# A change to a kernel

A Trainium2 kernel in raw Bass. Each change is traced through the code before it is run; then its result is given, and at the end why.

## The inputs

From the reference program:

~~~python
D_MODEL = 1024
BATCH = 1
SEQ = 256
DEPTH = 2
D_MIX = D_MODEL
D_GROUP = D_MIX // 4
HEAD_DIM = 64
RET_HEADS = D_GROUP // HEAD_DIM
ML_HEADS = D_GROUP // HEAD_DIM
CHUNK = 128
S5_CH = 16
S5_GROUPS = D_GROUP // S5_CH
S5_STATE = 64
HY_ORDER = 2
HY_EMB = 33
HY_BANDS = (HY_EMB - 1) // 2
HY_FFN = 64
HY_FAST_DECAY = 0.3
HY_SLOW_DECAY = 1.5
HY_TARGET = 1e-2
SHORT_CONV = 3
D_FF = 2816
N_EXPERTS = 8
TOP_K = 2
D_FF_EXPERT = 3584
ROPE_BASE = 10000.0
EPS = 1e-5
DN_ALPHA = (2 * DEPTH) ** 0.25
DN_BETA = (8 * DEPTH) ** -0.25
N_DENSE = (DEPTH + 1) // 2
N_MOE = DEPTH // 2
RET_COLS = 4 * D_GROUP
S5_COLS = D_GROUP
HY_COLS = (HY_ORDER + 1) * D_GROUP
ML_COLS = 4 * D_GROUP + 4 * ML_HEADS
D_IN = RET_COLS + S5_COLS + HY_COLS + ML_COLS
kernel_name = "hybrid_parallel_heads_encoder"
~~~

The reference program's inputs, by name, type and shape:

~~~text
x: float32 [1, 256, 1024]
ln_in_w: float32 [1024]
ln_in_b: float32 [1024]
w_in: float32 [2, 1024, 3088]
w_out: float32 [2, 1024, 1024]
ret_gn_w: float32 [2, 256]
s5_a_re: float32 [2, 2, 16, 64]
s5_a_im: float32 [2, 2, 16, 64]
s5_log_dt: float32 [2, 2, 16]
s5_b_re: float32 [2, 16, 64, 16]
s5_b_im: float32 [2, 16, 64, 16]
s5_c_re: float32 [2, 2, 16, 16, 64]
s5_c_im: float32 [2, 2, 16, 16, 64]
s5_d: float32 [2, 256]
s5_w_glu: float32 [2, 256, 256]
hy_conv_w: float32 [2, 3, 768]
hy_conv_b: float32 [2, 768]
hy_w1: float32 [2, 33, 64]
hy_b1: float32 [2, 64]
hy_w2: float32 [2, 64, 64]
hy_b2: float32 [2, 64]
hy_w3: float32 [2, 64, 1024]
hy_freq: float32 [2, 64]
hy_bias: float32 [2, 2, 256]
ml_conv_w: float32 [2, 3, 512]
ml_conv_b: float32 [2, 512]
ml_gate_b: float32 [2, 4, 4]
ml_gn_w: float32 [2, 256]
ln1_w: float32 [2, 1024]
ln1_b: float32 [2, 1024]
ln2_w: float32 [2, 1024]
ln2_b: float32 [2, 1024]
ffn_w1: float32 [1, 1024, 2816]
ffn_w3: float32 [1, 1024, 2816]
ffn_w2: float32 [1, 2816, 1024]
moe_router: float32 [1, 1024, 8]
moe_w1: float32 [1, 8, 1024, 3584]
moe_w3: float32 [1, 8, 1024, 3584]
moe_w2: float32 [1, 8, 3584, 1024]
~~~

## The kernel

This version passes the check below. Parts that the changes do not touch are left out, as marked.

~~~python
import math
from contextlib import ExitStack
import numpy as np
import concourse.bass as bass
from concourse import mybir
F32 = mybir.dt.float32
F32R = mybir.dt.float32r
I32 = mybir.dt.int32
ALU = mybir.AluOpType
ACT = mybir.ActivationFunctionType
AX = mybir.AxisListType
P = 128
D = 1024
L = 256
TT = L // P
KT = D // P
DEPTH = 2
# ... lines 18 to 25 left out
EPS = 1e-5
ALPHA = (2 * DEPTH) ** 0.25
# ... lines 28 to 30 left out
SLOTS = 4
# ... lines 32 to 34 left out
HS = KT // 2
UPW = 2 * KT * FC
# ... lines 37 to 39 left out
MOE_SLOTS = (2, 3, 0, 1)
# ... lines 41 to 45 left out
WIN_LOADS = ((0, (0, 3)), (1, (8, 9)), (2, (10, 11)), (1, (1, 2)), (2, (6, 7)), (0, (4, 5)))
WOUT_LOADS = ((1, 2), (2, 7))
OUT_ORDER = (3, 2, 0, 1)
TILES = ((0, 1), (1, 0), (0, 1), (1, 0), (0, 1))
# ... lines 50 to 70 left out
def trunk(nc, x, ln, const, par, w_in, w_out, ffn, moe, tab, out):
    ctx = ExitStack()
    with ctx:
        place_of = {}
        def sb(name, shape, dt=F32):
            tensor = ctx.enter_context(nc.sbuf_tensor(name, shape, dt))
            place_of[name] = nc.sbuf_base - 4 * math.prod(shape[1:])
            assert name in ("lead", "over") or place_of[name] % (4 * LINE) == 128
            return tensor
        def sem(name):
            return ctx.enter_context(nc.semaphore(name))
# ... lines 82 to 85 left out
        ring = [sb(f"ring{i}", [P, SLOT]) for i in range(SLOTS)]
        h = sb("h", [P, TT, D])
        lnb = sb("lnb", [P, 2 * D])
        cst = sb("cst", [P, CONST_W])
        pr = sb("pr", [P, PAR_W])
        hT = sb("hT", [P, KT, L])
        ret = sb("ret", [P, 2048])
        vo = sb("vo", [P, -(-TT * VO // LINE) * LINE])
        uT = sb("uT", [P, 2, L])
        cv = sb("cv", [P, 10, L])
# ... lines 96 to 108 stand in the diff
        ex_w2_hi = [over_sb(f"ex_w2_hi{i}", a, 0, [P, 2 * D]) for i, a in enumerate(("spec", "hT"))]
        ex_mid = [over_sb("ex_mid_hi", "cv", 2048, [P, 2, L]), over_sb("ex_mid_lo", "uT", 0, [P, 2, L])]
        assert UPW <= CONST["rot_c"][0] and 2 * KT * P <= PAR["gate_w"][0]
        ex_up_hi = over_sb("ex_up_hi", "cst", 0, [P, KT, 2 * FC])
        assert all(place_of[f"ring{i}"] == place_of["ring0"] + 4 * i * SLOT for i in range(SLOTS))
        win = [nc.alloc_sbuf_tensor_at(f"win{i}", [P, MIX], F32, offset=place_of["ring0"] + 4 * i * MIX)
               for i in range(3)]
        ring_lo = [over_sb(f"ring_lo{i}", f"ring{i}", 0, [P, SLOT]) for i in range(SLOTS)]
        ex_x = [[over_sb(f"ex_x{i}_{n}", a, q * KT * P, [P, KT, P]) for q, n in enumerate(("hi", "lo"))]
# ... lines 118 to 124 left out
        place = [over_sb(f"place{i}", "sc", 1536 + i * 256, [P, L]) for i in range(2)]
        bank = [ctx.enter_context(nc.psum_tensor(f"bank{i}", [P, 512], F32)) for i in range(8)]
# ... lines 127 to 166 left out
        def s5_table(i):
            src = ring[3][:, i * 1024:(i + 1) * 1024] if i < 6 else ring[2][:, (i - 2) * 1024:(i - 1) * 1024]
# ... lines 169 to 188 left out
        def sm(a, n):
            return small[:, a:a + n]
        mv = sm(0, 4).rearrange("p (t s) -> p t s", t=2)
        bst = sm(4, 24).rearrange("p (t c s) -> p t c s", t=2, c=2)
        var, rstd = sm(28, 2), sm(30, 2)
        hmean, hvar, hrstd = sm(32, 8), sm(40, 8), sm(48, 8)
        gts = sm(56, 32).rearrange("p (t g) -> p t g", t=2)
        colsb = sm(88, 32)
        emm, den, rden = sm(120, 16), sm(136, 16), sm(152, 16)
# ... lines 198 to 203 stand in the diff
        cmp1 = vo[:, 192:320].rearrange("p (t a b) -> p t a b", t=2, a=8)
        cmp2 = vo[:, 320:448].rearrange("p (t a b) -> p t a b", t=2, a=8)
        rt1 = vo[:, 448:456]
        sil = [sc[:, i * 256:(i + 1) * 256] for i in range(2)]
        mid = sc[:, 512:768]
        alpha_id = sc[:, 768:768 + P]
        acc = ret[:, :].rearrange("p (t d) -> p t d", t=2)
        o = spec[:, :, :, :].rearrange("p s t n -> p s (t n)")
        LAST = ((0, 0), (1, 0), (0, 1), (1, 1))
        LAST_BANK = (6, 7, 4, 5)
        s_id, s_cst, s_par, s_ln = sem("identity_in"), sem("const_in"), sem("params_in"), sem("ln_in")
        s_x = [sem(f"x_in{t}") for t in range(TT)]
# ... lines 216 to 219 left out
        up_in = [sem(f"ex_up_loaded{i}") for i in range(SLOTS)]
        w2_in = [sem(f"ex_w2_loaded{i}") for i in range(SLOTS)]
# ... lines 222 to 227 stand in the diff
            sem("filt_mm"), sem("filt_reduced"), sem("filt_sin"), sem("filt_raw"), sem("filt_windowed"),
            sem("filt_squared"), sem("filt_norm_sum"), sem("filt_norm_sqrt"), sem("filt_plus_minus"),
# ... lines 230 to 234 left out
        pj, u_ev, cv_c, cv_ev, rot_ev, vg_ev, vo_ev, gate_ev, silqk = (
            sem("proj_psum"), sem("u_evac"), sem("conv_centre"), sem("conv_done"), sem("rotary_done"),
            sem("ret_vg_ready"), sem("ml_vo_ready"), sem("gates_ready"), sem("ml_qk_ready"))
        z_tr, z_tm, z_sp, z_pr, z_iv, z_out = (
            sem("hy_z_transposed"), sem("hy_z_tm"), sem("hy_spec_psum"), sem("hy_product"),
            sem("hy_inverse"), sem("hy_z_ready"))
        r_tr, r_qk, r_s, r_st, r_o = (
# ... lines 242 to 253 left out
        d_x, d_uh, d_ul, d_up, d_sil, d_pr, d_mh, d_mid, d_wh, d_dn = (
# ... lines 255 to 257 left out
        q_res = sem("residual_scaled")
# ... lines 259 to 264 left out
        e_p, e_g, e_xg, e_tm, e_t, e_sil, e_mid, e_dn, e_y, e_sc, e_acc = (
# ... lines 266 to 298 left out
        def _(sp):
# ... lines 300 to 304 left out
            def load_win(l, j):
                b, _ = win_use(l, j)
                if j >= 3:
                    before = WIN_LOADS[{3: 1, 4: 2, 5: 0}[j]] if j < 6 else WIN_LOADS[j - 3]
                    sp.wait_ge(pj, 12 * l + POS[before[1][1]] + 1)
                src = w_in[l, j] if j < 6 else w_out[l, j - 6]
                sp.dma_start(win[b][:, :], src).then_inc(win_in[b], 16)
            def load_up(c, chunk):
                s = MOE_SLOTS[c % SLOTS]
                sp.dma_start(ring[s][:, 0:UPW], chunk[:, 0:UPW]).then_inc(up_in[s], 16)
# ... lines 315 to 320 left out
            def load_ln(n):
# ... lines 322 to 326 left out
                elif n:
                    sp.wait_ge(h_ready, 2 * n)
                sp.dma_start(ln_home(n), ln[n]).then_inc(s_ln, 16)
            for t in range(TT):
                sp.dma_start(h[:, t, :], x[t * P:(t + 1) * P, :]).then_inc(s_x[t], 16)
# ... lines 332 to 346 left out
            sp.wait_ge(n_tr, 2)
            load_ln(1)
# ... lines 349 to 355 stand in the diff
            sp.wait_ge(freed, 9)
            load_win(1, 0)
# ... lines 358 to 377 left out
            sp.wait_ge(mix_ready, 8)
# ... lines 379 to 407 left out
            for c in range(2):
                sp.wait_ge(o_ready, 2 + c)
                part = slice(c * 512, (c + 1) * 512)
                sp.dma_start(out[P:2 * P, part], o[:, 1, part]).then_inc(s_out, 16)
            sp.wait_ge(s_out, 16 * 3)
        @block.gpsimd
        def _(po):
            nc.gpsimd.memset(mhalf, -0.5).then_inc(init, 1)
            po.wait_ge(init, 1)
            for n in range(NLN):
# ... lines 418 to 432 left out
                for i, t in enumerate(TILES[n]):
                    po.wait_ge(ln_var, 2 * n + i + 1)
                    nc.gpsimd.tensor_tensor(rstd[:, t:t + 1], var[:, t:t + 1], mhalf[:, 0:1], ALU.pow
                                            ).then_inc(ln_rstd, 1)
        @block.tensor
        def _(pe):
            mm, tr = nc.tensor.matmul, nc.tensor.transpose
            def keep_busy(count, b):
                for _ in range(count):
                    mm(bank[b][:, 384:512], ident, ident, start=True, stop=True)
            def logits(i):
                t = TILES[3][i]
                rw = W("router").rearrange("p (k n) -> p k n", k=KT)
                for k in range(KT):
                    if k % HS == 0:
                        pe.wait_ge(ht_ready, 12 + 2 * i + k // HS + 1)
# ... lines 449 to 454 stand in the diff
                        keep_busy(6, 4)
                    elif n == 3 and i:
# ... lines 457 to 459 left out
                    pe.wait_ge(h_ready, 2 * n + i + 1)
                    for j in range(2):
                        for q in range(4):
                            k = 4 * j + q
                            ins = tr(bank[HT_BANK[n] + 2 * t + j][:, q * P:(q + 1) * P], h[:, t, k * P:(k + 1) * P],
                                     ident)
# ... lines 466 to 474 stand in the diff
                    pe.wait_ge(s_par, 16 * (l + 1))
                    pe.wait_ge(s_pos, 16)
                    mm(pb[0][0:64, 0:L], w1_feat, z_feat, start=True, stop=True).then_inc(f_mm, 1)
                elif k == 1:
                    pe.wait_ge(f_sin, 2 * l + 1)
                    mm(pb[1][0:64, 0:L], W("hy_w12", 64), fx[3], start=True, stop=True).then_inc(f_mm, 1)
# ... lines 481 to 509 left out
            def unit(l, i):
# ... lines 511 to 519 left out
                j, part = next((j, w[1].index(i)) for j, w in enumerate(WIN_LOADS) if i in w[1])
# ... lines 521 to 541 left out
                ins.then_inc(pj, 1)
            def hyena_transposes(l, n):
# ... lines 544 to 546 left out
                else:
                    pe.wait_ge(z_out, 2 * l + 1)
                for t in range(TT):
                    for c in range(2):
                        src = cv[:, c, t * P:(t + 1) * P]
# ... lines 552 to 587 left out
            def ret_scores(l, a):
# ... lines 589 to 592 left out
                if a >= 2:
                    pe.wait_ge(r_st, 4 * l + a - 1)
# ... lines 595 to 598 left out
            def ret_out(l, a):
                pe.wait_ge(r_st, 4 * l + a + 1)
# ... lines 601 to 625 left out
            def ml_scores(l, a):
                o = HD * (a % 2)
                if a == 0:
                    pe.wait_ge(silqk, 2 * l + 2)
                    pe.wait_ge(z_out, 2 * l + 2)
# ... lines 631 to 642 left out
            def ml_out(l, a):
                if a == 0:
# ... lines 645 to 647 left out
                    pe.wait_ge(r_st, 4 * l + 4)
# ... lines 649 to 671 left out
            def s5_y(l, i):
# ... lines 673 to 677 left out
                for n in range(4):
                    d, part = n // 2, n % 2
# ... lines 680 to 691 left out
            done = {}
            def out_product(l, group, b):
# ... lines 694 to 699 left out
                t, hf = b // 2, b % 2
# ... lines 701 to 715 left out
                if n == 3:
                    assert b == OUT_ORDER[sum(done[key] == 4 for key in done if key[0] == l) - 1]
                    ins.then_inc(mix_ready, 1)
# ... lines 719 to 892 left out
            def dense():
                NU = 2 * NC_FF
                def up(u):
                    for w in range(2):
# ... lines 897 to 905 stand in the diff
                    pe.wait_ge(d_mid, 2 * u + 2)
                    w2 = ff_w2 if u < NU - 1 else ff_w2_end
                    for t in range(TT):
                        for hf in range(2):
                            for n, (i, j) in enumerate(SPLIT):
                                ins = mm(bank[2 * t + hf][:, :], ff_mid[i][:, u % 2, t * P:(t + 1) * P],
                                         w2[j][:, hf * 512:(hf + 1) * 512], start=False,
# ... lines 913 to 915 left out
                    ins.then_inc(d_dn, 1)
                for u in range(NU):
# ... lines 918 to 923 stand in the diff
                for k in range(7, 11):
                    pre(1, k)
# ... lines 926 to 942 left out
            mm(bank[5][:, NE:2 * NE], K("before"), sel[:, 1, :], start=False, stop=True).then_inc(q_pos, 1)
            mm(bank[3][:, 0:NE], K("ones"), sel[:, 0, :], start=True, stop=False)
            mm(bank[3][:, 0:NE], K("ones"), sel[:, 1, :], start=False, stop=True).then_inc(q_pos, 1)
# ... lines 946 to 958 left out
            def placing(x):
                pe.wait_ge(e_xg, 4 * (x // 2) + 3)
                if x % 2:
                    pe.wait_ge(e_acc, 4 * (x - 1))
# ... lines 963 to 966 left out
            def scatter(x, q0):
# ... lines 968 to 971 left out
                for q in (q0, q0 + 1):
                    if q >= 2:
                        pe.wait_ge(e_acc, x * 4 + (q - 1))
# ... lines 975 to 978 left out
            def scatter_last(x):
                pe.wait_ge(e_t, x + 1)
                pe.wait_ge(e_acc, 4 * x)
                for (t, hf), b in zip(LAST, LAST_BANK):
                    pe.wait_ge(e_yl, x * 2 + hf + 1)
# ... lines 984 to 987 left out
            def up(g, carried):
                x, c = g // NC_E, g % NC_E
                b = bank[4 + g % 2]
                lo = ring_lo[MOE_SLOTS[g % SLOTS]][:, 0:UPW].rearrange("p (k n) -> p k n", k=KT)
# ... lines 992 to 1009 left out
            def down(g):
# ... lines 1011 to 1017 left out
                lo = ring_lo[MOE_SLOTS[g % SLOTS]]
# ... lines 1019 to 1034 left out
            def all_experts(b):
# ... lines 1036 to 1039 left out
                for i in range(CH):
# ... lines 1041 to 1052 left out
                    elif x < x0 + NE - 1:
                        if c == 7:
                            pe.wait_ge(e_acc, 4 * x)
# ... lines 1056 to 1063 left out
            crowded = pe.value_load(over[0:1, 0:1], min_val=0, max_val=1)
            with pe.If(crowded == 1):
                all_experts(1)
# ... lines 1067 to 1082 stand in the diff
                            bank[HT_BANK[n] + 2 * t + j][:, :].rearrange("p (q n) -> p q n", q=4), ACT.Copy
                            ).then_inc(ht_ready, 1)
# ... lines 1085 to 1090 left out
            def pre(l, k):
# ... lines 1092 to 1095 left out
                elif k in (3, 5):
                    t = (k - 3) // 2
                    ac.wait_ge(f_win, 4 * l + 2 * t + 2)
                    act(fsq[t], filt[:, t], ACT.Square).then_inc(f_sq, 1)
# ... lines 1100 to 1102 left out
                elif k == 11:
                    act(s5v[5], s5v[3], ACT.Abs).then_inc(ach, 1)
                    act(s5v[6], s5v[3], ACT.Sin, scale=TURN).then_inc(c_exp, 1)
                    ac.wait_ge(ach, l + 1)
                    ac.wait_ge(s_pos, 16)
                    act(s5v[7], s5v[5], ACT.Sin, scale=-TURN, bias=K("halfpi")).then_inc(c_exp, 1)
                elif 13 <= k < 21:
# ... lines 1110 to 1119 left out
                    act(b[:, 1], tfr, ACT.Sin, scale=TURN).then_inc(t_tab, 1)
                    act(b[:, 0], tfr, ACT.Abs).then_inc(t_tab, 1)
                    ac.wait_ge(t_tab, 3 * v + 2)
                    act(b[:, 0], b[:, 0], ACT.Sin, scale=-TURN, bias=K("halfpi")).then_inc(t_tab, 1)
# ... lines 1124 to 1126 left out
            def take_unit(l, i):
                b = bank[UNIT_BANK[POS[i]]]
                ac.wait_ge(pj, 12 * l + POS[i] + 1)
                if i == 0:
                    act(uT[:, :, :], b[:, :].rearrange("p (t n) -> p t n", t=2), ACT.Copy).then_inc(u_ev, 1)
                elif i < 6:
                    for q in range(2):
                        t = 2 * (i - 1) + q
                        act(cv[:, t, :], b[:, q * L:(q + 1) * L], ACT.Identity,
                            scale=conv_w[:, t, 1:2], bias=conv_w[:, t, 3:4]).then_inc(cv_c, 1)
# ... lines 1137 to 1148 left out
            def hyena(l, n):
                u = 2 * l + n
                ac.wait_ge(z_tr, u + 1)
                act(sc[:, 0:512], bank[0][:, :], ACT.Copy).then_inc(z_tm, 1)
# ... lines 1153 to 1158 left out
            def ret_qk(l):
                for half in range(2):
                    ac.wait_ge(r_tr, 2 * l + half + 1)
                    act(qkT[:, 2 * half:2 * half + 2, :], bank[4 + half][:, :].rearrange("p (q n) -> p q n", q=2),
                        ACT.Copy).then_inc(r_qk, 1)
            def ml_gates(l, j):
                ac.wait_ge(m_gt, 2 * l + j + 1)
                ac.wait_ge(b_y, 8 * l + 2)
                act(g4[:, 2 * j:2 * j + 2, :], bank[4][0:H, :].rearrange("p (k n) -> p k n", k=2),
                    ACT.Copy).then_inc(m_g4, 1)
            def ml_log(l):
                ac.wait_ge(m_abs, l + 1)
                act(ex, ex, ACT.Exp, scale=-1.0).then_inc(m_exp, 1)
                ac.wait_ge(m_exp, l + 1)
                act(ex, ex, ACT.Ln, bias=1.0).then_inc(m_ln, 1)
# ... lines 1174 to 1176 left out
            def ml_exps(l, a):
# ... lines 1178 to 1181 left out
                for d in range(2):
                    m, n = (0, 1) if d == 0 else (1, 0)
                    col = (d * 2 + m) * H + a
                    act(w[:, 3 * d + 2], c[:, d * L + n * P:d * L + (n + 1) * P], ACT.Exp, scale=-1.0,
                        bias=colsb[:, col:col + 1]).then_inc(m_w, 1)
                    for t in range(TT):
                        col = (d * 2 + t) * H + a
                        act(w[:, 3 * d + t], wmask[:, a % 2, d, t, :], ACT.Exp,
                            bias=colsb[:, col:col + 1]).then_inc(m_w, 1)
# ... lines 1191 to 1196 left out
            def mix_0():
# ... lines 1198 to 1234 left out
                s5_gate(0)
                ml_exps(0, 0)
# ... lines 1237 to 1242 stand in the diff
                take_unit(1, 8)
                take_unit(1, 9)
# ... lines 1245 to 1262 left out
                head_out(2, 4, W("ret_gn"), 0)
                ml_exps(1, 0)
# ... lines 1265 to 1270 stand in the diff
                act(ex_up_hi[:, HS * q:HS * (q + 1), :], wt[:, HS * q:HS * (q + 1), :], ACT.Copy).then_inc(e_uh, 1)
            def ff_up_hi(u, w):
                s, v = ff_use(u // 2)
# ... lines 1274 to 1280 stand in the diff
            evacuate_h(0)
            for l in range(DEPTH):
                if l == 0:
# ... lines 1284 to 1294 stand in the diff
                        if u < 2 * NC_FF - 1:
                            ac.wait_ge(d_up, 2 * u + 1)
                            ff_up_hi(u + 1, 0)
# ... lines 1298 to 1303 left out
                        ac.wait_ge(d_up, 2 * u + 2)
# ... lines 1305 to 1308 left out
                        act(ff_mid[0][:, u % 2, :], mid, ACT.Copy).then_inc(d_mh, 1)
# ... lines 1310 to 1315 left out
                                ac.wait_ge(t_st[q], 16 * 4)
                            ff_w2_hi(u + 1, ff_w2_end)
# ... lines 1318 to 1325 stand in the diff
                ac.wait_ge(e_g, 4 * m + (q + 1))
                for i in range(2):
                    ins = act(ex_x[(2 * m + i) % 3][0][:, 2 * q:2 * q + 2, :],
                              bank[6 + q % 2][:, :].rearrange("p (k e s) -> p k e s", k=2, e=2)[:, :, i, :], ACT.Copy)
                ins.then_inc(e_xh, 1)
            def take_y(x):
                for q in range(2):
# ... lines 1333 to 1336 left out
                    act(y_hi[:, q * 512:(q + 1) * 512], bank[2 * (x % 2) + q][:, :], ACT.Copy).then_inc(e_y, 1)
            def mid_hi(g):
                ac.wait_ge(e_mt, g + 1)
                act(ex_mid[0][:, g % 2, :], bank[4 + g % 2][:, 0:L], ACT.Copy).then_inc(e_mh, 1)
            def all_experts(b):
                x0 = b * NE
                if b:
                    ac.wait_ge(o_ready, 3)
                    ac.wait_ge(up_in[MOE_SLOTS[CH % SLOTS]], 16 * (CH // SLOTS + 1))
# ... lines 1346 to 1350 left out
                for i in range(CH):
# ... lines 1352 to 1359 left out
                    if more:
                        ac.wait_ge(up_in[after], 16 * ((g + 1) // SLOTS + 1))
                        ac.wait_ge(e_uu, 2 * g + 1)
                        split_up(0, after)
                    if not more:
                        ac.wait_ge(w2_in[here], 16 * (g // SLOTS + 1))
                        ac.wait_ge(e_dn, g + 1)
                        for f, done_ in enumerate((e_lh, e_wh)):
                            act(ex_w2_hi[g % 2][:, f * D:(f + 1) * D], ring[here][:, UPW + f * D:UPW + (f + 1) * D],
                                ACT.Copy).then_inc(done_, 1)
# ... lines 1370 to 1373 left out
                    split_up(1, after)
                    ac.wait_ge(w2_in[here], 16 * (g // SLOTS + 1))
                    ac.wait_ge(e_dn, g + 1)
                    act(ex_w2_hi[g % 2][:, :], ring[here][:, UPW:SLOT], ACT.Copy).then_inc(e_wh, 1)
                    if c == 1 and x > x0:
# ... lines 1379 to 1384 stand in the diff
            with ac.If(crowded == 1):
                all_experts(1)
                ac.wait_ge(ln_var, 2 * NLN + 2)
                act(rstd, var, ACT.Sqrt).then_inc(o_sd, 1)
        @block.vector
        def _(ve):
            tt, ts, stt = nc.vector.tensor_tensor, nc.vector.tensor_scalar, nc.vector.scalar_tensor_tensor
            count = [0]
            def link(ins):
                count[0] += 1
                ins.then_inc(dch, 1)
# ... lines 1396 to 1403 stand in the diff
                    ts(var[:, t:t + 1], mv[:, t, 1:2], EPS, None, ALU.add).then_inc(ln_var, 1)
                for i, t in enumerate(TILES[n]):
                    if n or i == 0:
                        stats(i, t)
                    if n == 0 and i == 0:
                        stats(1, TILES[0][1])
                    if i == 0:
                        ve.wait_ge(s_ln, 16 * (n + 1))
                    for c in range(2):
                        part = slice(c * 512, (c + 1) * 512)
                        ins = stt(out=h[:, t, part], in0=src(t, c), scalar=mv[:, t, 0:1], in1=ln_home(n)[:, part],
                                  op0=ALU.subtract, op1=ALU.mult)
                    link(ins)
# ... lines 1417 to 1431 stand in the diff
                    ve.wait_ge(d_dn, 2 * NC_FF)
            def pre_norm(l):
                ve.wait_ge(f_sqrt, l + 1)
                link(nc.vector.reciprocal(rnorm_[l], rnorm_[l]))
            def s5_angle(l):
# ... lines 1437 to 1443 left out
                tt(tf, th, tf, ALU.subtract).then_inc(c_th, 1)
            def pre(l, k):
                fx, filt, pm, rnorm, pb = fx_[l], filt_[l], pm_[l], rnorm_[l], pre_bank[l]
                if k in (0, 1):
# ... lines 1448 to 1455 left out
                    ts(fx[2], fx[2], 3.1415925, -3.1415925, ALU.min, ALU.max).then_inc(f_red, 1)
# ... lines 1457 to 1504 left out
                elif k < 21:
# ... lines 1506 to 1523 left out
                    tt(tfr, ph, kk, ALU.subtract).then_inc(t_ph, 1)
# ... lines 1525 to 1537 left out
            def rotary(l, i):
                t = i - 6
                b = bank[UNIT_BANK[POS[i]]]
                ve.wait_ge(pj, 12 * l + POS[i] + 1)
# ... lines 1542 to 1552 left out
            def gates(l):
                ve.wait_ge(pj, 12 * l + POS[9] + 1)
# ... lines 1555 to 1573 left out
            def hyena_gate(l, n):
# ... lines 1575 to 1579 left out
                dst = cv[:, 0:2, :] if n == 0 else yT[:, 4:6, :]
                tt(dst, cv[:, 0:2, :], cv[:, 2 + 2 * n:4 + 2 * n, :], ALU.mult).then_inc(z_out, 1)
            def head_norm(m, o):
# ... lines 1583 to 1588 left out
                ts(hvar, hvar, 1.0 / HD, EPS, ALU.mult, ALU.add).then_inc(n_var, 1)
# ... lines 1590 to 1595 left out
            def ret_decay(l, a):
# ... lines 1597 to 1602 left out
                ins.then_inc(r_st, 1)
# ... lines 1604 to 1607 left out
            def ml_rows_a(l):
# ... lines 1609 to 1611 left out
                stt(out=ex, in0=f, scalar=-1.0, in1=f, op0=ALU.mult, op1=ALU.max).then_inc(m_abs, 1)
            def ml_rows_b(l):
# ... lines 1614 to 1623 left out
                stt(out=nmrow, in0=acum, scalar=-1.0, in1=crow, op0=ALU.mult, op1=ALU.subtract).then_inc(m_rows, 1)
# ... lines 1625 to 1680 left out
            def s5_tile_scan(l, i):
# ... lines 1682 to 1701 left out
                stt(out=x2[:, 0], in0=T[:, 1], scalar=-1.0, in1=p2[:, 1], op0=ALU.mult, op1=ALU.mult).then_inc(b_x, 1)
# ... lines 1703 to 1838 left out
            def up_lo(g, q, s):
                ve.wait_ge(e_uh, g * 2 + (q + 1))
                half = slice(q * UPW // 2, (q + 1) * UPW // 2)
                hi = ex_up_hi[:, HS * q:HS * (q + 1), :].rearrange("p k n -> p (k n)")
                tt(ring_lo[s][:, half], ring[s][:, half], hi.bitcast(F32), ALU.subtract).then_inc(e_ul, 1)
# ... lines 1844 to 1873 stand in the diff
                        if u == 1:
                            s5_angle(1)
                        ve.wait_ge(d_sil, u + 1)
                        tt(mid, sil[u % 2], bank[4 + u % 2][:, L:2 * L], ALU.mult).then_inc(d_pr, 1)
                        if u < 2 * NC_FF - 1:
                            ff_up_lo(u + 1, 1)
                        ve.wait_ge(d_mh, u + 1)
                        tt(ff_mid[1][:, u % 2, :], mid, ff_mid[0][:, u % 2, :].bitcast(F32), ALU.subtract
# ... lines 1882 to 1893 left out
                    layer_norm(2, lambda t, c: bank[2 * t + c][:, :], dense_done)
                    for k in range(7, 11):
                        pre(1, k)
            lg, sel, el = rt[0], rt[1], rt[2]
            def keep_h_lo(i, t):
# ... lines 1899 to 1905 stand in the diff
            other, own = bc(lg, 2, NE), bc(lg, 3, NE)
            tt(cmp1, other, own, ALU.is_gt)
# ... lines 1908 to 1911 left out
            ts(sel, rt[3], 1.5, None, ALU.is_lt).then_inc(q_sel, 1)
            ve.wait_ge(q_sel, 1)
            ts(rt[4], sel, -4096.0, 4096.0, ALU.mult, ALU.add)
            link(nc.vector.tensor_reduce(rt1[:, 0:2], lg, AX.X, ALU.max))
            tt(el, lg, bc(rt1[:, 0:2], 2, NE), ALU.subtract).then_inc(q_l, 1)
# ... lines 1917 to 1920 left out
            def gates_and_total():
# ... lines 1922 to 1928 left out
                ts(over[:, 0:1], rt1[:, 6:7], P + 0.5, None, ALU.is_gt).then_inc(q_px, 1)
# ... lines 1930 to 1937 left out
            def add(x, q0):
                for q in (q0, q0 + 1):
                    ve.wait_ge(e_sc, x * 4 + (q + 1))
                    part = acc[:, q // 2, (q % 2) * 512:(q % 2 + 1) * 512]
                    stt(out=part, in0=bank[6 + q % 2][:, :], scalar=comb[:, q // 2, x % NE:x % NE + 1], in1=part,
                        op0=ALU.mult, op1=ALU.add).then_inc(e_acc, 1)
# ... lines 1944 to 1951 left out
            def take_y_lo(x):
                for q in range(2):
                    ve.wait_ge(e_y, x * 2 + (q + 1))
                    tt(y_lo[:, q * 512:(q + 1) * 512], bank[2 * (x % 2) + q][:, :],
                       y_hi[:, q * 512:(q + 1) * 512].bitcast(F32), ALU.subtract).then_inc(e_yl, 1)
            def mid_lo(g):
                ve.wait_ge(e_mh, g + 1)
                tt(ex_mid[1][:, g % 2, :], bank[4 + g % 2][:, 0:L], ex_mid[0][:, g % 2, :].bitcast(F32),
                   ALU.subtract).then_inc(e_mid, 1)
            def w2_lo(g):
                s = MOE_SLOTS[g % SLOTS]
                ve.wait_ge(e_wh, g + 1)
                tt(ring_lo[s][:, UPW:SLOT], ring[s][:, UPW:SLOT], ex_w2_hi[g % 2][:, :].bitcast(F32),
                   ALU.subtract).then_inc(e_wl, 1)
            def w2_lo_half(g, f):
# ... lines 1967 to 1971 left out
                part = slice(UPW + f * D, UPW + (f + 1) * D)
                tt(ring_lo[s][:, part], ring[s][:, part], ex_w2_hi[g % 2][:, f * D:(f + 1) * D].bitcast(F32),
                   ALU.subtract).then_inc((e_ll, e_wl)[f], 1)
            def add_last(x, n):
                t, hf = LAST[n]
# ... lines 1977 to 1997 stand in the diff
                take_y_lo(x)
# ... lines 1999 to 2018 stand in the diff
            def all_experts(b):
                x0 = b * NE
                if b:
                    for q in range(2):
                        up_lo(CH, q, MOE_SLOTS[CH % SLOTS])
                prepare(x0 // 2)
                if not b:
# ... lines 2026 to 2033 stand in the diff
                    after = MOE_SLOTS[(g + 1) % SLOTS]
                    more = i < CH - 1
# ... lines 2036 to 2070 left out
            with ve.If(crowded[0] == 1):
                ts(posx, posx, float(P), None, ALU.subtract).then_inc(q_px, 1)
# ... lines 2073 to 2166 left out
        .transpose(1, 0, 2).reshape(P, MIX) for w in WIN_LOADS]) for l in range(DEPTH)])
# ... lines 2168 to 2185 left out
~~~

## The check

Each version is built for the chip and then run in the instruction-level simulator with its race detector on. The run must end, and the outputs must be finite and agree with the reference within bounds. A version can fail by a data race, a semaphore race, a deadlock, NaN or inf, wrong values, a read of memory that it has not written, or a refusal by the build. The simulator fills memory that was never written with NaN and refuses most reads of bytes that still belong to an earlier tile.

## Change 1, to the kernel above

~~~diff
--- before.py
+++ after.py
@@ -96,13 +96,14 @@
         yT = sb("yT", [P, KT, L])
         spec = sb("spec", [P, 2, TT, 512])
         sc = sb("sc", [P, 2048])
-        small = sb("small", [P, 360])
+        small = sb("small", [P, 368])
         over = sb("over", [P, 8], I32)
         def over_sb(name, under, first, shape):
             return nc.alloc_sbuf_tensor_at(name, shape, F32R, offset=place_of[under] + 4 * first)
         xs = f"ring{SPLIT_SLOT}"
         ff_x = [over_sb("ff_x_hi", "hT", 0, [P, KT, L]), over_sb("ff_x_lo", xs, 0, [P, KT, L])]
         ff_up = [over_sb(f"ff_up_{n}", xs, (1 + i) * KT * L, [P, 2, KT, P]) for i, n in enumerate(("hi", "lo"))]
+        ff_up_first = [over_sb(f"ff_up_first_{n}", "ring0", i * KT * L, [P, 2, KT, P]) for i, n in enumerate(("hi", "lo"))]
         ff_w2 = [over_sb(f"ff_w2_{n}", "lnb", i * D, [P, D]) for i, n in enumerate(("hi", "lo"))]
         ff_w2_end = [over_sb(f"ff_w2_end_{n}", "yT", i * D, [P, D]) for i, n in enumerate(("hi", "lo"))]
         ff_mid = [over_sb(f"ff_mid_{n}", "sc", 1024 + i * 512, [P, 2, L]) for i, n in enumerate(("hi", "lo"))]
@@ -198,6 +199,8 @@
         s5v = [sm(168 + 16 * i, 16) for i in range(11)]
         mexp = sm(344, 1)
         mhalf = sm(345, 8)
+        sums = sm(353, 4).rearrange("p (t c) -> p t c", t=2)
+        nmean, squares = sm(357, 2), sm(359, 2)
         rt = [vo[:, 16 * i:16 * i + 16].rearrange("p (t e) -> p t e", t=2) for i in range(8)]
         posx = vo[:, 128:160].rearrange("p (t e) -> p t e", t=2)
         comb = vo[:, 160:192].rearrange("p (t e) -> p t e", t=2)
@@ -222,6 +225,7 @@
         dch, ach, pch = sem("dve_chain"), sem("act_chain"), sem("pool_chain")
         ln_var, ln_rstd, h_ready, ht_ps, ht_ready = (
             sem("ln_var"), sem("ln_rstd"), sem("h_ready"), sem("ht_transposed"), sem("ht_ready"))
+        ln_mean, ln_sq = sem("ln_minus_mean"), sem("ln_squares_summed")
         mix_ready = sem("residual_psum")
         init = sem("init_done")
         f_mm, f_red, f_sin, f_raw, f_win, f_sq, f_sum, f_sqrt, f_pm, f_spm, f_spec = (
@@ -349,7 +353,7 @@
             sp.wait_ge(n_ev, 2)
             sp.wait_ge(z_out, 2)
             sp.dma_start(pr[:, :], par[1]).then_inc(s_par, 16)
-            sp.wait_ge(mix_ready, 4)
+            sp.wait_ge(d_up, 2)
             load_ff(2)
             for i in range(3, NC_FF):
                 load_ff(i)
@@ -449,6 +453,8 @@
                     ins = mm(bank[6][:, t * NE:(t + 1) * NE], hT[:, k, t * P:(t + 1) * P], rw[:, k, :],
                              start=(k == 0), stop=(k == KT - 1))
                 ins.then_inc(q_lg, 1)
+            def scaled_h(t, hf):
+                mm(bank[2 * t + hf][:, :], alpha_id, h[:, t, hf * 512:(hf + 1) * 512], start=True, stop=False)
             def transposes_of_h(n):
                 for i, t in enumerate(TILES[n]):
                     if n == 1 and i:
@@ -466,9 +472,8 @@
                         ins.then_inc(ht_ps, 1)
                     if n == 1:
                         pe.wait_ge(d_id, 1)
-                        for hf in range(2):
-                            mm(bank[2 * t + hf][:, :], alpha_id, h[:, t, hf * 512:(hf + 1) * 512],
-                               start=True, stop=False)
+                        for hf in range(2 - i):
+                            scaled_h(t, hf)
             def pre(l, k):
                 fx, fsq, pm, pb = fx_[l], fsq_[l], pm_[l], pre_bank[l]
                 if k == 0:
@@ -897,9 +902,9 @@
                         pe.wait_ge(d_ul, 2 * u + w + 1)
                         for k in range(KT):
                             if u == w == 0 and k % HS == 0:
-                                pe.wait_ge(d_x, 2 + 2 * (k // HS))
+                                pe.wait_ge(d_x, 3 + k // HS)
                             for n, (i, j) in enumerate(SPLIT):
-                                ins = mm(bank[4 + u % 2][:, w * L:(w + 1) * L], ff_up[j][:, w, k, :],
+                                ins = mm(bank[4 + u % 2][:, w * L:(w + 1) * L], (ff_up if u else ff_up_first)[j][:, w, k, :],
                                          ff_x[i][:, k, :], start=(k == 0 and n == 0), stop=(k == KT - 1 and n == 2))
                         ins.then_inc(d_up, 1)
                 def down(u):
@@ -918,6 +923,8 @@
                     up(u)
                     if u:
                         down(u - 1)
+                    else:
+                        scaled_h(TILES[1][1], 1)
                     if u in PRE1:
                         pre(1, PRE1[u])
                 down(NU - 1)
@@ -1067,16 +1074,17 @@
         @block.scalar
         def _(ac):
             act = nc.scalar.activation
-            def keep_h(t):
+            def keep_h_hi(t):
                 act(h_hi[t][:, :], h[:, t, :], ACT.Copy).then_inc(q_hi, 1)
-                act(acc[:, t, :], h[:, t, :], ACT.Copy, scale=ALPHA).then_inc(q_res, 1)
+            def sum_squares(src, t, done):
+                ac.wait_ge(ln_mean, done)
+                act(sc[:, 1024:2048], src[:, t, :], ACT.Square, bias=nmean[:, t:t + 1],
+                    accum_out=squares[:, t:t + 1]).then_inc(ln_sq, 1)
             def evacuate_h(n):
                 dst = ff_x[0] if n == 1 else hT
                 for i, t in enumerate(TILES[n]):
                     if n == 3 and i:
-                        ac.wait_ge(up_in[MOE_SLOTS[0]], 16)
-                        split_up(0, MOE_SLOTS[0])
-                        keep_h(TILES[3][0])
+                        keep_h_hi(TILES[3][0])
                     for j in range(2):
                         ac.wait_ge(ht_ps, 4 * n + 2 * i + j + 1)
                         act(dst[:, 4 * j:4 * j + 4, t * P:(t + 1) * P],
@@ -1237,6 +1245,9 @@
                 ml_exps(0, 1)
                 ml_exps(0, 2)
                 ml_exps(0, 3)
+                ac.wait_ge(pj, 12)
+                for w in range(2):
+                    ff_up_hi(0, w)
                 head_out(1, 4, W("ml_gn"), 6)
             def mix_1():
                 take_unit(1, 0)
@@ -1265,6 +1276,11 @@
                 ml_exps(1, 1)
                 ml_exps(1, 2)
                 ml_exps(1, 3)
+                ac.wait_ge(z_out, 4)
+                ac.wait_ge(r_st, 8)
+                ac.wait_ge(up_in[MOE_SLOTS[0]], 16)
+                for q in range(2):
+                    split_up(q, MOE_SLOTS[0])
                 head_out(3, 4, W("ml_gn"), 6)
             def split_up(q, s):
                 wt = ring[s][:, 0:UPW].rearrange("p (k n) -> p k n", k=KT)
@@ -1274,7 +1290,8 @@
                 if w == 0 and u % 2 == 0:
                     ac.wait_ge(loaded[s], v)
                 wt = ring[s][:, 0:2 * KT * FC].rearrange("p (k w n) -> p k w n", k=KT, w=2)
-                act(ff_up[0][:, w], wt[:, :, w, (u % 2) * P:(u % 2 + 1) * P], ACT.Copy).then_inc(d_uh, 1)
+                act((ff_up if u else ff_up_first)[0][:, w], wt[:, :, w, (u % 2) * P:(u % 2 + 1) * P], ACT.Copy
+                    ).then_inc(d_uh, 1)
             def ff_w2_hi(u, dst):
                 w2 = ring[ff_use(u // 2)[0]][:, 2 * KT * FC + (u % 2) * D:][:, 0:D]
                 act(dst[0][:, :], w2, ACT.Copy).then_inc(d_wh, 1)
@@ -1284,11 +1301,11 @@
                     mix_0()
                 else:
                     mix_1()
+                a, b = TILES[2 * l + 1]
+                sum_squares(h, a, 2 * l + 1)
                 if l == 0:
-                    ac.wait_ge(mix_ready, 4)
                     act(alpha_id, ident, ACT.Copy, scale=ALPHA).then_inc(d_id, 1)
-                    for w in range(2):
-                        ff_up_hi(0, w)
+                sum_squares(h, b, 2 * l + 2)
                 evacuate_h(2 * l + 1)
                 if l == 0:
                     for u in range(2 * NC_FF):
@@ -1318,8 +1335,9 @@
                         if u == 1:
                             s5_radius(1)
                     evacuate_h(2)
-            keep_h(TILES[3][1])
-            split_up(1, MOE_SLOTS[0])
+            keep_h_hi(TILES[3][1])
+            for t in TILES[3]:
+                act(acc[:, t, :], h[:, t, :], ACT.Copy, scale=ALPHA).then_inc(q_res, 1)
             ac.wait_ge(q_l, 1)
             act(rt[2], rt[2], ACT.Exp).then_inc(q_ex, 1)
             def take_x(m, q):
@@ -1379,6 +1397,8 @@
                         take_y(x - 1)
                 mid_hi(b * CH + CH - 1)
                 take_y(x0 + NE - 1)
+                for t in range(TT):
+                    sum_squares(acc, t, 2 * DEPTH + 2 * b + t + 1)
             all_experts(0)
             ac.wait_ge(q_px, 2)
             crowded = ac.value_load(over[0:1, 0:1], min_val=0, max_val=1)
@@ -1396,8 +1416,8 @@
                 ve.wait_ge(dch, count[0])
             def layer_norm(n, src, ready):
                 def stats(i, t):
-                    for c in (OUT_ORDER[2 * i] % 2, OUT_ORDER[2 * i + 1] % 2) if n % 2 else range(2):
-                        ready(i, t, c)
+                    ready(i)
+                    for c in range(2):
                         ins = nc.vector.bn_stats(bst[:, t, c, :], src(t, c))
                     link(ins)
                     link(nc.vector.bn_aggr(mv[:, t, :], bst[:, t].rearrange("p c s -> p (c s)")))
@@ -1417,15 +1437,45 @@
                     ve.wait_ge(ln_rstd, 2 * n + i + 1)
                     stt(out=h[:, t, :], in0=h[:, t, :], scalar=rstd[:, t:t + 1], in1=ln_home(n)[:, D:2 * D],
                         op0=ALU.mult, op1=ALU.add).then_inc(h_ready, 1)
+            def minus_mean(t):
+                ts(nmean[:, t:t + 1], sums[:, t, 0:1], sums[:, t, 1:2], -1.0 / D, ALU.add, ALU.mult).then_inc(ln_mean, 1)
+            def variance(t, done):
+                ve.wait_ge(ln_sq, done)
+                ts(var[:, t:t + 1], squares[:, t:t + 1], 1.0 / D, EPS, ALU.mult, ALU.add).then_inc(ln_var, 1)
+            def mixed_norm(l):
+                n = 2 * l + 1
+                a, b = TILES[n]
+                cen_ = ret.rearrange("p (t d) -> p t d", t=TT)
+                def residual(q):
+                    ve.wait_ge(mix_ready, 4 * l + q + 1)
+                    t, c = OUT_ORDER[q] // 2, OUT_ORDER[q] % 2
+                    part = h[:, t, c * 512:(c + 1) * 512]
+                    link(stt(out=part, in0=part, scalar=ALPHA, in1=bank[2 * t + c][:, :], op0=ALU.mult, op1=ALU.add,
+                             accum_out=sums[:, t, c:c + 1]))
+                def centre(i, t):
+                    ve.wait_ge(ln_mean, 2 * l + i + 1)
+                    link(stt(out=cen_[:, t, :], in0=h[:, t, :], scalar=nmean[:, t:t + 1], in1=lnb[:, 0:D],
+                             op0=ALU.add, op1=ALU.mult))
+                def scale(i, t):
+                    ve.wait_ge(ln_rstd, 2 * n + i + 1)
+                    stt(out=h[:, t, :], in0=cen_[:, t, :], scalar=rstd[:, t:t + 1], in1=lnb[:, D:2 * D],
+                        op0=ALU.mult, op1=ALU.add).then_inc(h_ready, 1)
+                residual(0)
+                residual(1)
+                minus_mean(a)
+                ve.wait_ge(s_ln, 16 * (n + 1))
+                centre(0, a)
+                residual(2)
+                variance(a, 2 * l + 1)
+                residual(3)
+                minus_mean(b)
+                scale(0, a)
+                variance(b, 2 * l + 2)
+                centre(1, b)
+                scale(1, b)
             def of(tensor):
                 return lambda t, c: tensor[:, t, c * 512:(c + 1) * 512]
-            def mixed(l):
-                def ready(i, t, c):
-                    ve.wait_ge(mix_ready, 4 * l + OUT_ORDER.index(2 * t + c) + 1)
-                    part = h[:, t, c * 512:(c + 1) * 512]
-                    link(stt(out=part, in0=part, scalar=ALPHA, in1=bank[2 * t + c][:, :], op0=ALU.mult, op1=ALU.add))
-                return ready
-            def dense_done(i, t, c):
+            def dense_done(i):
                 if i == 0:
                     ve.wait_ge(d_half, 1)
                 else:
@@ -1844,30 +1894,34 @@
             def ff_up_lo(u, w):
                 ve.wait_ge(d_uh, 2 * u + w + 1)
                 wt = ring[ff_use(u // 2)[0]][:, 0:2 * KT * FC].rearrange("p (k w n) -> p k w n", k=KT, w=2)
-                tt(ff_up[1][:, w], wt[:, :, w, (u % 2) * P:(u % 2 + 1) * P], ff_up[0][:, w].bitcast(F32),
+                dst = ff_up if u else ff_up_first
+                tt(dst[1][:, w], wt[:, :, w, (u % 2) * P:(u % 2 + 1) * P], dst[0][:, w].bitcast(F32),
                    ALU.subtract).then_inc(d_ul, 1)
             def ff_w2_lo(u, dst):
                 ve.wait_ge(d_wh, u + 1)
                 w2 = ring[ff_use(u // 2)[0]][:, 2 * KT * FC + (u % 2) * D:][:, 0:D]
                 tt(dst[1][:, :], w2, dst[0][:, :].bitcast(F32), ALU.subtract).then_inc(d_mid, 1)
-            layer_norm(0, of(h), lambda i, t, c: ve.wait_ge(s_x[t], 16))
+            layer_norm(0, of(h), lambda i: ve.wait_ge(s_x[TILES[0][i]], 16))
             for l in range(DEPTH):
                 ve.wait_ge(ht_ready, 8 * l + 4)
                 if l == 0:
                     mix_0()
                 else:
                     mix_1()
-                layer_norm(2 * l + 1, of(h), mixed(l))
+                for w in range(2):
+                    if l == 0:
+                        ff_up_lo(0, w)
+                    else:
+                        up_lo(0, w, MOE_SLOTS[0])
+                mixed_norm(l)
                 if l == 0:
-                    ff_up_lo(0, 0)
-                    for j in range(2):
-                        for i, t in enumerate(TILES[1]):
+                    for i, t in enumerate(TILES[1]):
+                        for j in range(2):
                             ve.wait_ge(ht_ready, 4 + 2 * i + j + 1)
                             k, c = 4 * j, t * P
                             tt(ff_x[1][:, k:k + 4, c:c + P],
                                bank[HT_BANK[1] + 2 * t + j][:, :].rearrange("p (q n) -> p q n", q=4),
                                ff_x[0][:, k:k + 4, c:c + P].bitcast(F32), ALU.subtract).then_inc(d_x, 1)
-                    ff_up_lo(0, 1)
                     for u in range(2 * NC_FF):
                         if u < 2 * NC_FF - 1:
                             ff_up_lo(u + 1, 0)
@@ -1899,7 +1953,6 @@
                 ve.wait_ge(q_res, i + 1)
                 ve.wait_ge(q_hi, i + 1)
                 tt(h_lo[:, t, :], h[:, t, :], h_hi[t][:, :].bitcast(F32), ALU.subtract).then_inc(q_lo, 1)
-            up_lo(0, 0, MOE_SLOTS[0])
             keep_h_lo(0, TILES[3][0])
             ve.wait_ge(q_lg, 2)
             link(nc.vector.tensor_copy(lg, bank[6][:, 0:16].rearrange("p (t e) -> p t e", t=2)))
@@ -1977,21 +2030,13 @@
                 ve.wait_ge(e_sc, x * 4 + n + 1)
                 part = acc[:, t, hf * 512:(hf + 1) * 512]
                 stt(out=part, in0=bank[LAST_BANK[n]][:, :], scalar=comb[:, t, x % NE:x % NE + 1], in1=part,
-                    op0=ALU.mult, op1=ALU.add).then_inc(e_acc, 1)
+                    op0=ALU.mult, op1=ALU.add, accum_out=sums[:, t, hf:hf + 1]).then_inc(e_acc, 1)
             def last_norm(b):
                 x = b * NE + NE - 1
-                def stats(t):
-                    for c in range(2):
-                        ins = nc.vector.bn_stats(bst[:, t, c, :], acc[:, t, c * 512:(c + 1) * 512])
-                    link(ins)
-                    link(nc.vector.bn_aggr(mv[:, t, :], bst[:, t].rearrange("p c s -> p (c s)")))
-                    ts(var[:, t:t + 1], mv[:, t, 1:2], EPS, None, ALU.add).then_inc(ln_var, 1)
                 def centre(t):
-                    for c in range(2):
-                        part = slice(c * 512, (c + 1) * 512)
-                        ins = stt(out=o[:, t, part], in0=acc[:, t, part], scalar=mv[:, t, 0:1], in1=lnb[:, part],
-                                  op0=ALU.subtract, op1=ALU.mult)
-                    link(ins)
+                    ve.wait_ge(ln_mean, 2 * DEPTH + 2 * b + t + 1)
+                    link(stt(out=o[:, t, :], in0=acc[:, t, :], scalar=nmean[:, t:t + 1], in1=lnb[:, 0:D],
+                             op0=ALU.add, op1=ALU.mult))
                 def scale(t, a, z):
                     stt(out=o[:, t, a:z], in0=o[:, t, a:z], scalar=rstd[:, t:t + 1], in1=lnb[:, D + a:D + z],
                         op0=ALU.mult, op1=ALU.add).then_inc(o_ready, 1)
@@ -1999,20 +2044,24 @@
                 for n in range(3):
                     add_last(x, n)
                 ve.wait_ge(e_acc, 4 * x + 3)
-                stats(0)
+                minus_mean(0)
                 add_last(x, 3)
                 ve.wait_ge(e_acc, 4 * x + 4)
-                stats(1)
+                minus_mean(1)
                 ve.wait_ge(s_ln, 16 * (NLN + b))
                 centre(0)
+                variance(0, 2 * DEPTH + 2 * b + 1)
                 if b:
+                    variance(1, 2 * DEPTH + 2 * b + 2)
                     ve.wait_ge(o_sd, 1)
                     link(nc.vector.reciprocal(rstd, rstd))
+                    scale(0, 0, D)
+                    centre(1)
                 else:
+                    centre(1)
                     ve.wait_ge(ln_rstd, 2 * NLN - 1)
-                scale(0, 0, D)
-                centre(1)
-                if not b:
+                    scale(0, 0, D)
+                    variance(1, 2 * DEPTH + 2)
                     ve.wait_ge(ln_rstd, 2 * NLN)
                 scale(1, 0, 512)
                 scale(1, 512, D)
@@ -2026,8 +2075,6 @@
                     gates_and_total()
                 for q in range(4):
                     x_lo(x0 // 2, q)
-                    if q == 1 and not b:
-                        up_lo(0, 1, MOE_SLOTS[0])
                 for i in range(CH):
                     g = b * CH + i
                     x, c = g // NC_E, g % NC_E
~~~

### Trace

1. Hunks in order.
   - `small` 360→368; new `ff_up_first` over ring0, at element 0 and KT*L.
   - New views `sums` 353..356, `nmean` 357..358, `squares` 359..360; new semaphores `ln_mean`, `ln_sq`.
   - SP: the wait before `load_ff(2)` goes from `mix_ready` 4 to `d_up` 2.
   - PE: `scaled_h` is split out; one of four residual matmuls moves after `up(0)`; `d_x` thresholds 2,4 become 3,4; u=0 uses `ff_up_first`.
   - ACT: `keep_h_hi`, `sum_squares` into `sc[1024:2048]`; early `ff_up_hi(0,w)` and `split_up(0/1)`; `q_res` copies come after.
   - DVE: `mixed_norm` replaces `layer_norm` for n=1,3; `ff_up_lo`/`up_lo` come earlier; `d_x` loop order changes; `last_norm` uses sums and squares.

2. Sizes. `small` is 360 fp32 = 1440 B, and 368 is 1472 B. `sb` asserts `place_of[name] % (4 * LINE) == 128` for every name except lead and over. `small` is followed only by `over`, which is exempt, so no later asserted place moves. `squares` ends at 361 < 368; `mhalf` ends at 353, where `sums` starts. Nothing overlaps.

3. `ff_up_first` spans 2·KT·P = 2048 elements per part at offsets 0 and 2048, so ring0[0:4096]. `win` buffers lie from ring0 at stride MIX. By `WIN_LOADS` with two units of 256 columns, MIX is KT·512 = 4096, so win0 = elements 0..4095. Its last layer-0 use is load 5, `(0,(4,5))`, or a w_out load: `WOUT_LOADS = ((1,2),(2,7))` names buffers 1 and 2 for w_out, so win0 ends with units 4 and 5. ACT waits `pj, 12` before `ff_up_hi(0,w)`, which is all 12 layer-0 units. Win0 is then read out. Does the old `ring0` carry the next load, `load_ff(2)`? That wait is now `d_up, 2`: both w of u=0 finished reading `ff_up_first`. d_up increments on the matmul that ends w=1, so the hi and lo reads are complete. Closed for that overwrite.

4. Does an S5 table or another layer-0 temporary sit in ring0? `s5_table` names ring[3] and ring[2] only. The w_out for layer 0 is in buffers 1 and 2, elements 4096..12287 from ring0; `ff_up_first` ends at 4096. SLOT = UPW+2D = 2·8·FC+2048; with FC=256, UPW=4096 and SLOT=6144. Those w_out bytes therefore cover ring0's tail and ring1. Old `load_ff(2)` waited for mix_ready 4 because of them. Does d_up 2 imply mix_ready 4? PE is in order: the products producing mix_ready 4 precede `up(0)`, and the skill states matmuls complete in program order. Closed.

5. Where does `ff_up_hi(0,w)` read from? `ring[ff_use(0)[0]]`, with `loaded[s]` waited at w=0, u=0. That slot must be loaded before mixing ends; SP order has `load_ff(0)`, `load_ff(1)` before `load_ff(2)`, at unprinted lines. Slots 2 and 3 hold s5 tables and win2 touches 8192..12287, i.e. ring1 up to 12288 = ring2's start. So slots 2 and 3 can load before the residual, and `SPLIT_SLOT` would be 1, whose `ff_up` area win buffers still occupied; this explains the new name. `ff_up_hi(1,0)` writes `ff_up` in xs after `d_up` 1. Closed.
   Could SP be blocked? `load_ff(0/1)` come before the changed wait, so no cycle from d_up.

6. Does DVE deadlock with ACT? ACT: `ml_exps(0,3)`, `ff_up_hi`, `head_out(1,...)`. DVE: all of `mix_0`, then `ff_up_lo(0,w)`, then `mixed_norm`. ACT's pj 12 needs only PE's units. `ff_up_lo` needs d_uh 1 and 2, issued before head_out; it then writes the lo half, elements 2048..4095 of ring0. The hi→lo order is by d_uh, and win0's readers precede through pj 12. Closed.

7. `mixed_norm(0)`: TILES[1]=(1,0), OUT_ORDER=(3,2,0,1). residual(0): t=1,c=1, accumulates `sums[1,1]`; residual(1): t=1,c=0. `link` waits dch. `minus_mean(1)`: (sum0+sum1)·(-1/1024), ln_mean 1. ACT waits 1, with nmean[1]; Square(h−mean) summed to squares[1]; variance = squares/D+EPS. Values right. residual(2),(3) are tile 0; ln_mean 2. `variance(a)` waits ln_sq 1. rstd by Pool: ln_var 2n+i+1 = 3,4. The counts match layer_norm's two increments.
   `centre` writes cen_ over `ret`. Who reads ret then? The ret data (2048) is consumed by retention; head-norm work and possibly `ml` output could use it, but residual(0) waits mix_ready, after PE's out products, which need all normalized heads. So earlier consumers on the chain are finished. `scale` waits ln_rstd and the centre link passed.

8. Is `h` written while PE reads it? `scale(0,a)` rewrites h[:,1] after Pool's rstd, which follows ln_sq 1, so ACT's Square read of h[1] is complete. PE reads h after h_ready. For tile b the same holds through variance b before scale b.
   What of `squares` and `var` WAR for the later layers? var feeds Pool, whose ln_rstd is awaited. `nmean` of layer 1 follows. Closed.

9. `sum_squares` scribbles `sc[1024:2048]`, also `ff_mid` (1024..2047) and `place` (1536..2047). Between a and b two Square writes hit the same bytes: same ACT queue, WAW, with `d_id` copy between for l=0 but nothing between for l=1 except `ln_mean` waits. The second waits ln_mean 2, which DVE issues after variance(a) waited ln_sq 1; so the first completed. Before the first, sc in mixing is closed by mix_ready as in step 7. After: mid writes at l=0 come after evacuate, and ACT's ff_mid writes follow d_up, after h_ready, after ln_sq 2. Final: two `sum_squares(acc,t)` in the tail; ln_mean 6 is issued by `minus_mean(1)` without waiting ln_sq 5. DVE order: minus_mean(0), add_last 3, minus_mean(1), centre(0), variance(0). So the second Square can write the same sc bytes while the first is in flight, with no wait between. Is it a race? ACT queue is strict FIFO, and writes stream in order on one engine; WAW on the same engine. The passing code has similar: `act(sc...)` repeats. The skill's warning concerns read-after-write only. `split_up` etc. also give no parallel; the left-out scratch use does not decide it.

10. Also `sc` in the tail: `place` and `sil` are read by PE scatter and DVE. Placing for x=7 is read by `scatter_last`; Square for t=0 waits ln_mean 5, after e_acc 4x+3, not the fourth. `scatter_last` reads place (sc 1536..2047) for its (1,1) product, last in LAST, while Square writes `sc[1024:2048]`. Do the last tokens read place? `place` holds [P,L] matrices named for placing, and scatter_last waits `e_t` x+1; whether it reads `place` or a transposed `placeT` is at lines 984–987, left out. LAST=((0,0),(1,0),(0,1),(1,1)): the first Square starts after accumulations 1–3, and item 3 is tile 1, hf 1.

11. Order check on that: e_acc 4x+3 means e_sc 4x+3, so three PE groups are complete; the fourth waits only `e_yl` 2x+2, already met by the third (hf=1). PE issues it directly after the third, with a different bank. DVE's add_last(2) takes hundreds of ns, then minus_mean, then ACT. PE would normally be finished, but no semaphore printed orders ACT's Square(0) after the fourth group. Does `add_last(x,3)` order it? It waits e_sc 4x+4, yet comes after `minus_mean(0)`. So if PE reads `place`, a WAR lacks an order. The name `place`, F32R, [P, L] = slots by tokens, fits the lhsT of scatter: out[t tokens] = place[:, t·128..].T @ y. The `e_t` wait announces it. A vector-clock detector would report it, independent of timing, unless it judges by times.

12. `acc` in the tail: Square(0) reads acc[0], complete by e_acc 4x+3 ((0,0),(0,1)). Square(1) waits after 4x+4. `o` over spec: `ex_w2_hi[0]` lies there too; PE has finished with e_dn. `sums[:,t,hf]` indices match LAST. Crowded branch b=1: ln_mean 7,8, ln_sq 7,8 match. Non-crowded ln_var 9,10 feed Pool's pow: `2*NLN-1`=9,10 with NLN=5. The o_sd branch waits ln_var 12. Consistent.

13. Dense: DVE d_x order now tile1 j0, j1, tile0 j0, j1; k=0 needs tile1 j0 and tile0 j0 = 3 increments; k=4 needs 4. Correct. `scaled_h` hf=1 of tile 0 starts bank 1 after up(0) and before down(0), whose start=False. h[0] is unchanged until layer_norm 2. Closed.

14. Layer 1 `split_up` waits z_out 4, r_st 8, up_in 16, then writes ex_up_hi over cst; `up_lo` on DVE writes the lo half in ring slot 2. cst constants after UPW are spared by the assert; those below are finished? ML still needs masks: `ml_exps` reads its `wmask` before; e_uh 1,2 are followed by up_lo. pr/ex_x users fall outside. e_uh/e_ul counts remain 2 for g=0. q_res is now after both q_hi: DVE keep_h_lo(0) waits q_res 1, which ACT issues after evacuate; PE transposes need only h_ready. No cycle.

15. The riskiest new access is Square(0) in the tail on `sc[1024:2048]` against the last scatter's read of `place[1]`. No printed line proves that read, since the matmul operand is unseen. The other moved accesses close by the waits quoted. The forecast leans to a pass, with the tail overlap the principal possible race.

Verdict before the run: it passes the check (chance of passing: 56 in 100).

### Result

The version failed with a data race.

~~~text
RaceCondition: Single-core race (core 0)
WRITE(sc) without proper synchronization with prior op READ(place1_86) which is PE instruction #6768, but this WRITE is only synchronized with PE instructions through #6766.
Prior Instruction I-8942 :  PE Matmult out=[dt.float32@bank5_set:[[512, 128], [1, 512]]] in=[dt.float32r@y_lo_80_set+512:[[1024, 128], [1, 512]], dt.float32r@place1_86_set+128:[[256, 128], [1, 128]]] start_tensor_calc=False stop_tensor_calc=True tile_size=(128, 128) tile_position=(0, 0)  update:S[ex_scatter_psum]++1
Current Instruction I-15979 : ACT Activation wait:S[ln_minus_mean]>=5 out=[dt.float32@sc_set+1024:[[2048, 128], [1, 1024]], dt.float32@small_set+359:[[368, 128], [1, 1]]] in=[dt.float32@ret_set:[[2048, 128], [1, 1024]], dt.float32@small_set+357:[[368, 128], [1, 1]], 1, 0] func=ActivationFunctionType.Square  update:S[ln_squares_summed]++1
~~~

## Trying a fix

Steps 10 and 11 found it. PE #6768 is the fourth product: bank5 is `LAST_BANK[3]`, `y_lo`+512 is hf 1, `place1`+128 is tile 1. Square's `ln_mean` 5 orders PE only through #6766. ACT must wait for the fourth `e_sc` of the last expert.

~~~diff
--- before.py
+++ after.py
@@ -1398,4 +1398,5 @@
                 mid_hi(b * CH + CH - 1)
                 take_y(x0 + NE - 1)
+                ac.wait_ge(e_sc, 4 * (x0 + NE - 1) + 4)
                 for t in range(TT):
                     sum_squares(acc, t, 2 * DEPTH + 2 * b + t + 1)
~~~

The count 4x+4 is the one `add_last(x, 3)` waits for, so every read of `place1` ends before either Square, in both branches. The fourth product needs `e_yl`, which follows `take_y`, and nothing from Square, so no cycle is expected. The remaining risk is the second tail Square overwriting the first one's scratch with queue order alone, or a fault in left-out lines that the stop hid. Chance of passing: 84 in 100.

The patched version failed with a data race.

~~~text
RaceCondition: Single-core race (core 0)
WRITE(sc) without proper synchronization with prior op WRITE(sc) which is Activation instruction #942, but this WRITE is only synchronized with Activation instructions through #941.
Prior Instruction I-15980 : ACT Activation wait:S[ln_minus_mean]>=5 out=[dt.float32@sc_set+1024:[[2048, 128], [1, 1024]], dt.float32@small_set+359:[[368, 128], [1, 1]]] in=[dt.float32@ret_set:[[2048, 128], [1, 1024]], dt.float32@small_set+357:[[368, 128], [1, 1]], 1, 0] func=ActivationFunctionType.Square  update:S[ln_squares_summed]++1
[cut]
~~~

### A second try, on top of the first

The first try's cause held: the message names no PE read any more, and a second fault that it hid now shows. The WRITE to `sc` conflicts with Activation #942, itself a Square whose printed line waits `ln_mean` 5 and writes `sc`+1024 for 1024 elements. The writer's own line is cut; the next Square in the tail is the t=1 one, with the same scratch. It waits `ln_mean` 6, which `minus_mean(1)` raises before `variance(0, ...)` waits `ln_sq` 5. Queue order alone does not satisfy the check, contrary to the end of step 9. ACT must see the earlier Square's own `ln_sq` count. The pairs in the two layers have it through `variance(a, ...)`, which precedes `minus_mean(b)`. So the wait belongs in the tail loop, which serves both branches.

~~~diff
--- before.py
+++ after.py
@@ -1400,4 +1400,5 @@
                 ac.wait_ge(e_sc, 4 * (x0 + NE - 1) + 4)
                 for t in range(TT):
+                    ac.wait_ge(ln_sq, 2 * DEPTH + 2 * b + t)
                     sum_squares(acc, t, 2 * DEPTH + 2 * b + t + 1)
             all_experts(0)
~~~

Before the tail `ln_sq` stands at 4, so t=0 waits 4 and t=1 waits 5; in the second branch they wait 6 and 7. Each is the count of the Squares already issued, so no wait can block itself, and a later increment follows its wait. Other rewrites of `nmean`, `var` and `sums` are covered by waits on `ln_mean`, `ln_rstd` and `e_acc`. A fault in the crowded branch's left-out lines remains possible. Chance of passing: 88 in 100.

The patched version passed the check.

The run confirms that the two waits close both reported conflicts; the patched version was not run on a chip. It cures the first fault and keeps the change, but Square(0) now starts only after the fourth product has completed, and Square(1) only after Square(0) has completed. The second wait is there for the check: no printed line reads the squares written to the scratch. A scratch away from `place` could avoid the first wait. The `ln_sq` wait for t=0 adds no order: DVE waits for that count in an earlier `variance` before it runs the `minus_mean(0)` that Square(0) awaits. Only the t=1 wait answers the second message.

## Why change 1 failed

The rule that decides the first fault is from its message: a write needs a semaphore path from every earlier read of the same bytes by another engine. Before the change the tail had no such write: `last_norm` took its statistics on DVE with `bn_stats` into `bst`. The Trainium skill says that engines are independent and unsynchronized access is a real hazard, so a chip could corrupt the last product, though timing may often spare it.

The second message gives a further rule: for these ScalarE writes the check also asks that a write be ordered, through an awaited completion, after ScalarE's own earlier write of the same bytes. Both tail Squares write a throwaway output, so their order with each other is not shown to alter a value on a chip. Chip: not run.

The trace in hindsight. Steps 10 and 11 reached the exact pair, then step 15 still leaned to a pass because "the matmul operand is unseen". The printed lines sufficed for a strong inference: `place` has two buffers, `placing(x)` branches on `x % 2`, and `scatter_last` waits `e_t`. Step 11 itself showed that no printed semaphore orders the fourth group.

Step 9 saw that the second tail Square could overwrite the scratch of the first with no wait between, and excused it because the skill's warning "concerns read-after-write only". The second run refused that pair. Step 9's other ground, that `act(sc...)` repeats in the passing code, was no match: the repeat in `hyena` first waits for the next `z_tr`, and those transposes wait for `z_out`, so something is awaited between the two writes. Step 15 was therefore also false in saying that the other moved accesses close by the waits quoted.

Step 9's claim that the layer-norm pair is ordered stands. In `mixed_norm` the order is `residual(2)`, `variance(a, ...)`, `residual(3)`, `minus_mean(b)`, so `ln_sq` is awaited first.

To carry over. When an added instruction needs a throwaway output, list every view laid over that scratch and check that the awaited semaphore values, directly or through a chain of waits, cover the last reader and the last writer of those bytes on every other engine, not just the data it consumes. On ScalarE list the engine's own earlier accesses to those bytes too: this check asks for a wait or an explicit drain after the engine's own last write.
